# A change to a kernel

A Trainium2 kernel in Tile. Each change is traced through the code before it is run; then its result is given, and at the end why.

## The inputs

From the reference program:

~~~python
D_MODEL = 1024
BATCH = 1
SEQ = 2048
DEPTH = 1
CHUNK = 64
MEM_LEN = 256
FOX_HEADS = 8
FOX_HEAD_DIM = 64
FOX_WIDTH = FOX_HEADS * FOX_HEAD_DIM
POOL_WIDTH = D_MODEL - FOX_WIDTH
POOL_WINDOWS = (2, 4, 8, 16)
POOL_GROUPS = len(POOL_WINDOWS)
POOL_GROUP_DIM = POOL_WIDTH // POOL_GROUPS
IN_COLS = 3 * FOX_WIDTH + POOL_WIDTH + FOX_HEADS
MEM_HEADS = 4
MEM_HEAD_DIM = 128
MEM_WIDTH = MEM_HEADS * MEM_HEAD_DIM
D_FF = ((-(-8 * D_MODEL // 3) + 255) // 256) * 256
Q_BLOCK = 128
EPS = 1e-6
kernel_name = "fox_pool_hybrid_encoder"
_drawn_inputs = setup_inputs
def setup_inputs(seed: int = 0) -> dict:
    key = jax.random.key(seed)
    ks = jax.random.split(key, 24)
    f32 = jnp.float32
    D = D_MODEL
    def nrm(k, shape, fan_in):
        return jax.random.normal(k, shape, f32) * (fan_in ** -0.5)
    def gain(k, shape):
        return 1.0 + 0.05 * jax.random.normal(k, shape, f32)
    return {
        "x": jax.random.normal(ks[0], (BATCH, SEQ, D), f32),
        "mem": jax.random.normal(ks[1], (BATCH, MEM_LEN, D), f32),
        "g_mix": gain(ks[2], (DEPTH, D)),
        "w_in": nrm(ks[3], (DEPTH, D, IN_COLS), D),
        "b_forget": 3.0 + 0.5 * jax.random.normal(ks[4], (DEPTH, FOX_HEADS), f32),
        "g_q_fox": gain(ks[5], (DEPTH, FOX_HEAD_DIM)),
        "g_k_fox": gain(ks[6], (DEPTH, FOX_HEAD_DIM)),
        "w_pool": nrm(ks[7], (DEPTH, POOL_GROUPS, POOL_GROUP_DIM, POOL_GROUP_DIM), POOL_GROUP_DIM),
        "pool_scale": gain(ks[8], (DEPTH, POOL_WIDTH)),
        "w_out": nrm(ks[9], (DEPTH, D, D), D),
        "g_mem_q": gain(ks[10], (DEPTH, D)),
        "g_mem_kv": gain(ks[11], (DEPTH, D)),
        "w_mem_q": nrm(ks[12], (DEPTH, D, MEM_WIDTH), D),
        "w_mem_kv": nrm(ks[13], (DEPTH, D, 2 * MEM_WIDTH), D),
        "g_q_mem": gain(ks[14], (DEPTH, MEM_HEAD_DIM)),
        "g_k_mem": gain(ks[15], (DEPTH, MEM_HEAD_DIM)),
        "w_mem_out": nrm(ks[16], (DEPTH, MEM_WIDTH, D), MEM_WIDTH),
        "g_ffn": gain(ks[17], (DEPTH, D)),
        "w_gate_up": nrm(ks[18], (DEPTH, D, 2 * D_FF), D),
        "w_down": nrm(ks[19], (DEPTH, D_FF, D), D_FF),
    }
def setup_inputs(seed=0):
    import zlib
    import numpy as np
    out = dict(_drawn_inputs(seed))
    spreads = {}
    factors = {'g_q_fox': 6.075,
     'g_k_fox': 5.966,
     'g_mem_q': 8.0,
     'g_mem_kv': 8.0,
     'g_q_mem': 8.0,
     'g_k_mem': 8.0,
     'g_ffn': 8.0}
    for name, (base, spread) in spreads.items():
        noise = np.random.default_rng([zlib.crc32(name.encode()), seed]).standard_normal(out[name].shape)
        drawn = base * np.exp(spread * noise) if base else spread * noise
        out[name] = __import__('jax').numpy.asarray(drawn.astype(out[name].dtype))
    for name, factor in factors.items():
        out[name] = (out[name] * factor).astype(out[name].dtype)
    return out
~~~

## The kernel

This version passes the check below. Parts that the changes do not touch are left out, as marked.

~~~python
from contextlib import ExitStack
import concourse.bass as bass
import concourse.tile as tile
from concourse import mybir
from concourse.masks import make_identity
from concourse._compat import with_exitstack
F32 = mybir.dt.float32
F32R = mybir.dt.float32r
AF = mybir.ActivationFunctionType
ALU = mybir.AluOpType
AX = mybir.AxisListType
PSUM = bass.MemoryType.PSUM
# ... lines 13 to 27 left out
NF = FF // P
# ... lines 29 to 34 left out
def block_kernel(ctx: ExitStack, tc: tile.TileContext, x, xT, memT, cols, rows, w_qkvf, w_p, w_pool, w_out,
# ... lines 36 to 40 left out
    def opened(stack, name, bufs=1, **kw):
# ... lines 42 to 46 left out
    def needs(inst, *others):
        for o in others:
            tc.add_manual_dep(inst.ins, o.ins.name, mybir.DependencyInfo(mybir.DependencyClass.Sync, mybir.DependencyReason.DATA))
# ... lines 50 to 126 left out
    def x_split(tiles, qs=range(4), *after):
        for q in qs:
            n, raw = tiles[q]
            hi = xp.tile([P, 2, B], F32R, tag="xhi", name="xhi", bufs=8)
            needs(act.copy(hi[:], raw[:]), *after)
# ... lines 132 to 154 left out
    with ExitStack() as c0:
# ... lines 156 to 273 left out
        mks, msk = ([zp.tile([P, MH, P], F32, tag="st", name="mks", bufs=4) for _ in range(2)] for _ in range(2))
# ... lines 275 to 298 left out
        with ExitStack() as c1:
# ... lines 300 to 348 left out
            def to_heads(i, zr, qs):
                rows_, done = zr
                for q in qs:
                    hi, lo = (zp.tile([P, 4, P], F32R, tag="st", name=f"st{c}", bufs=4) for c in "hl")
                    tp = tpp.tile([P, 4, P], F32, tag="tp", name="tp", bufs=3)
                    for e in range(4):
                        needs(turned(tp[:, e, :], rows_[:, q, e]), done)
# ... lines 356 to 407 left out
            def cumulated():
# ... lines 409 to 419 left out
                yield
# ... lines 421 to 428 left out
                yield
# ... lines 430 to 432 left out
                yield
# ... lines 434 to 437 left out
                yield
# ... lines 439 to 494 left out
            zs = [zpp.tile([P, 2, B], F32, tag="z", name="zp", bufs=4) for _ in range(NG)]
# ... lines 496 to 506 left out
            next(cum)
# ... lines 508 to 524 left out
    def load_head(h, pl, *after):
# ... lines 526 to 533 left out
        for to, src in (*loads, (cb[:], cdr[h].partition_broadcast(P))):
            needs(sp.dma_start(to, src), *after)
        return qs, kh, kl, cb
    with xstack:
# ... lines 538 to 599 left out
        with in_order():
            mixed, mxs, wop = {}, {}, {}
            for n in range(NB + 2):
                if 0 < n < NB:
                    hs, ls = nxt
                    zs = [zpp.tile([P, 2, B], F32, tag="z", name="zp", bufs=4) for _ in range(2)]
# ... lines 606 to 618 left out
                    if n <= 3:
                        next(cum)
# ... lines 621 to 662 left out
    with ExitStack() as c0:
# ... lines 664 to 693 left out
        def score_items(unit):
# ... lines 695 to 700 left out
            for q in range(4):
# ... lines 702 to 707 left out
                for c in range(b + 1):
# ... lines 709 to 729 left out
                    yield True
# ... lines 731 to 764 left out
        def value_items(unit):
# ... lines 766 to 783 left out
            for j in range(nk):
# ... lines 785 to 790 left out
                for q in range(q0, 4):
                    t_ = turned(tp[:, q * P:(q + 1) * P], rows[:, q, j % 8 * P:(j % 8 + 1) * P])
                    if j % 8 == 0:
                        needs(t_, exps[q])
# ... lines 795 to 810 left out
                yield True
# ... lines 812 to 835 left out
        def all_scores():
            for un in units:
# ... lines 838 to 845 left out
                yield from score_items(un)
# ... lines 847 to 849 left out
        def all_values():
            for un in units:
                yield from value_items(un)
        with in_order(EN.DVE, EN.Activation, EN.Pool):
# ... lines 854 to 857 left out
            while True:
                if more and lead < LEAD:
                    n = next(sg, None)
                    more = n is not None
                    lead += more
                else:
                    n = next(vg, None)
# ... lines 865 to 874 left out
    def turn(bank, src, n, hi, lo, gain=None, after=None):
        for q in range(0, n, 4):
            tp = bank()
            for e_ in range(4):
                if after is None:
                    pe.transpose(tp[:, e_], src[:, q + e_], ident[:])
                else:
                    needs(turned(tp[:, e_], src[:, q + e_]), after)
# ... lines 883 to 904 left out
    def token_ops(ps_, j, raw, names, eng=dve):
        x11, x12, x21, x22 = raw
        for n, x_ in enumerate(raw):
            sp.dma_start(x_, hTd[2 * ps_ + n // 2][j + 4 * (n % 2)])
# ... lines 909 to 913 left out
                pool.dma_start(late_d[nm][j][:], v)
        put("x11", x11)
        put("x12", x12)
        put("x22", x22)
        tt(x22, x21, x22, ALU.add)
        tt(x21, x11, x21, ALU.subtract, eng)
        yield
        tt(x11, x22, x11, ALU.subtract)
        put("s2", x11)
        put("s1", x22)
        put("s3", x21)
        tt(x12, x12, x11, ALU.subtract, eng)
        put("s4", x12)
        yield
    LATE = 4
    def turn_normed(i, q, hn, tp, st, after=None):
        for e_ in range(4):
            src = hn[:, e_ * P:(e_ + 1) * P]
            if after is None:
                pe.transpose(tp[:, e_], src, ident[:])
            else:
                needs(turned(tp[:, e_], src), after)
        dve.tensor_tensor(out=st, in0=tp[:], in1=gffn[:, q:q + 4].unsqueeze(2).to_broadcast([P, 4, P]), op=ALU.mult)
        pool.dma_start(hTd[i // 4][q:q + 4, :, i % 4 * P:(i % 4 + 1) * P].rearrange("k p t -> p k t"), st)
    def raw_in_v(j):
        v = hp.tile([P, 4, FT], F32, tag="v", name="xraw", bufs=2)
        return [v[:, n] for n in range(4)]
    places = []
    def word_pair():
        if not places:
            places.extend(range(8))
        t_ = pair_place(places.pop(0))
        return t_[:, 0], t_[:, 1]
    def weights_raw(t, pl, tag):
        raw = pl.tile([P, KD, 2, P], F32, tag=tag, name="graw", bufs=2 if tag == "v" else 1)
        sp.dma_start(raw[:], w_gu[t].rearrange("p (k a c) -> p k a c", k=KD, a=2))
        return raw
    def weight_steps(raw, w, tie=(), pair=None, first_pair=False):
        b = {(kh, a): raw[:, 4 * kh:4 * kh + 4, a] for kh in range(2) for a in range(2)}
        quad = lambda v: v.rearrange("p (k c) -> p k c", k=4)
        sum_ = lambda n: quad(hp.tile([P, FT], F32, tag="cm", name=n, bufs=3)[:])
        def put(nm, v):
            w[nm] = hi, lo = word_pair()
            w["cast"] = act.copy(quad(hi), v)
            needs(w["cast"], *(tie if nm == "t2" else ()))
            sub_hi(quad(lo), v, quad(hi))
        def put_half(v, *names):
            parts = word_pair()
            n = len(names) * B
            hi, lo = (t_[:, :n].rearrange("p (k c) -> p k c", c=P) for t_ in parts)
            act.copy(hi, v)
            sub_hi(lo, v, hi)
            for m, nm in enumerate(names):
                w[nm] = tuple(t_[:, m * B:(m + 1) * B] for t_ in parts)
        sub = lambda o, p_, q_: dve.tensor_tensor(out=o, in0=p_, in1=q_, op=ALU.subtract)
        put("b11", b[0, 0])
        yield
        t1 = sum_("t1")
        sub(t1, b[0, 1], b[0, 0])
        t2 = sum_("t2")
        sub(t2, b[1, 1], t1)
        t4 = b[1, 0] if pair is None else b[0, 0]
        sub(t4, b[1, 0], t2)
        def halves_():
            odd = b[1, 0]
            put_half(pair, "h11", "h21")
            both = sum_("ht")
            sub(both[:, :2], odd[:, :2], pair[:, :2])
            sub(both[:, 2:], odd[:, 2:], both[:, :2])
            put_half(both, "ht1", "ht2")
            sub(odd[:, :2], odd[:, 2:], odd[:, :2])
            put_half(odd, "ht3", "h22")
            sub(pair[:, 2:], pair[:, 2:], both[:, 2:])
            put_half(pair[:, 2:], "ht4")
        if pair is not None and not first_pair:
            halves_()
        put("t2", t2)
        yield
        put("t1", t1)
        yield
        sub(b[0, 1], b[1, 1], b[0, 1])
        put("t3", b[0, 1])
        if first_pair:
            yield
            halves_()
        put("t4", t4)
        put("b22", b[1, 1])
        yield
    def weight_ops(raw, tie=(), pair=None):
        w = {}
        for _ in weight_steps(raw, w, tie, pair):
            pass
        return w
    wwp = opened(hps, "wwp")
    wdp = opened(hps, "wdp")
    last_pair = []
    def pair_place(n):
        return (last_pair[0] if n == 7 else wwp).tile([P, 2, 512], F32R, tag=f"ww{n}", name=f"ww{n}", bufs=1)
    with ExitStack() as c0:
        ptp = opened(c0, "ptp")
        h1p = opened(c0, "h1p")
        w4 = opened(c0, "w4")
        w4.tile([P, 16], F32, name="wpad")
        tk = opened(c0, "tk")
        bigp = opened(c0, "bigp", space=PSUM)
        def h1t(i):
            h1 = h1p.tile([P, D], F32, tag="h1", name="h1", bufs=6)
            sp.dma_start(h1[:], h1d[i][:])
            return h1
        h1s = {}
        def load_tile(i):
            h1s[i] = h1t(i)
            for c in (i, i + 1):
                if c < NT and c not in cats:
                    load_cat(c)
                    split_cat(c)
        def out_fox(i, a):
            h1, (hi, lo) = h1s[i], cats[i][:2]
            ps = bigp.tile([P, 512], F32, tag="mm", name="mmps", bufs=2)
            for g in range(NG):
                mm3(ps[:], (hi[:, g], lo[:, g]), wof[g, a], g == 0, g == NG - 1)
            as_ = slice(a * 512, (a + 1) * 512)
            dve.tensor_tensor(out=h1[:, as_], in0=ps[:], in1=h1[:, as_], op=ALU.add)
            if a == 1 and 1 < i < NT - 1:
                sp.dma_start(cats[i][3], h1[:].rearrange("p (k d) -> p k d", k=KD))
        def transposed(src, n, hi, lo, gain=None, tag="tp", after=None):
            turn(lambda: bigp.tile([P, 4, P], F32, tag=tag, name="tp2", bufs=2), src, n, hi, lo, gain, after)
        def query(h1, first=False, row=None):
            hT = wdp.tile([P, 2, KD, P], F32R, tag="wd", name="hT", bufs=1)
            hTh, hTl = hT[:, 0], hT[:, 1]
            def turn_row():
                for q in range(0, KD, 4):
                    tp = bigp.tile([P, 4, P], F32, tag="tp", name="tp2", bufs=2)
                    for e_ in range(q, q + 4):
                        if row is None:
                            pe.transpose(tp[:, e_ - q], h1[:, e_ * P:(e_ + 1) * P], ident[:])
                        else:
                            turned(tp[:, e_ - q], row[:, e_])
                    act.copy(hTh[:, q:q + 4], tp[:])
                    sub_hi(hTl[:, q:q + 4], tp[:], hTh[:, q:q + 4])
            if first:
                turn_row()
                junk = ptp.tile([P, D + 16], F32, tag="pm1", name="junk", bufs=1)[:, :D]
            else:
                junk = hTl.rearrange("p k t -> p (k t)")
            ms = tk.tile([P, 1], F32, tag="hms", name="hms", bufs=2)
            act.activation(junk, h1[:], AF.Square, scale=1.0 / 32.0, accum_out=ms[:])
            r = tk.tile([P, 1], F32, tag="hr", name="hr", bufs=3)
            rsqrt(r[:], ms[:])
            if not first:
                turn_row()
            return r, hTh, hTl
        def query_norm(r, hTh, hTl):
            ps = bigp.tile([P, 512], F32, tag="mm", name="mmps", bufs=2)
            for k in range(KD):
                mm3(ps[:], (hTh[:, k], hTl[:, k]), wq[k], k == 0, k == KD - 1)
            mqt = ptp.tile([P, MW + 16], F32, tag="mq", name="mq", bufs=1)
            mq = mqt[:, :MW].rearrange("p (h d) -> p h d", h=MH)
            act.activation(mqt[:, :MW], ps[:], AF.Copy, scale=r[:])
            sq = hp.tile([P, MH, P], F32, tag="cm", name="mqsq", bufs=3)
            act.activation(sq[:], mq, AF.Square)
            ms4 = tk.tile([P, MH], F32, tag="ms4", name="ms4", bufs=2)
            dve.tensor_reduce(out=ms4[:], in_=sq[:], axis=AX.X, op=ALU.add)
            r4 = tk.tile([P, MH], F32, tag="r4", name="r4", bufs=2)
            rsqrt(r4[:], ms4[:], 1.0 / P)
            done = pool.tensor_tensor(out=mq, in0=mq, in1=r4[:].unsqueeze(2).to_broadcast([P, MH, P]), op=ALU.mult)
            return viewed(ptp, "mq", MW, pool).rearrange("p (h d) -> p h d", h=MH), done
# ... lines 1081 to 1147 left out
        def token_steps():
            for j in range(4):
                yield from token_ops(0, j, raw_in_v(j), SLABS)
        todo = token_steps()
        tokens = lambda n: [next(todo, None) for _ in range(n)]
        with in_order(EN.SP):
# ... lines 1154 to 1167 left out
            for n in range(NT + 1):
# ... lines 1169 to 1172 left out
                ahead = n < 4
                i = n + 2 if ahead else n + 1
                if i < NT and i not in h1s:
                    load_tile(i)
                    if not ahead:
# ... lines 1178 to 1210 left out
                if ahead:
# ... lines 1212 to 1216 left out
                if ahead:
# ... lines 1218 to 1234 left out
            head_steps = weight_steps(head_raw, head)
            for i in range(NT - 2, NT):
                for a in range(2):
                    out_mem(i, a)
                    next(head_steps)
    with hps, ExitStack() as c0:
# ... lines 1241 to 1256 left out
        def raws_of(op, again=False):
            if op == "x22":
                return [temp("xr", op) for _ in range(4)]
            t_ = wide_temp("xr")
            return [t_[:, :FT], t_[:, FT:]] + [temp("xr", "again" if again else "sum") for _ in range(2)]
# ... lines 1262 to 1265 left out
        emptied, copied, first_casts = [], [], []
        def put_late(op, js=range(4)):
            for j in js:
# ... lines 1269 to 1272 left out
                cast = act.copy(hi, late_raw[op][j])
                needs(cast, *(emptied[:1] + first_casts if op == "x22" else copied[:1]))
                sub_hi(lo, late_raw[op][j], hi)
            if op == "x22":
                first_casts.append(cast)
        quarters = {}
        def quarter_ops(raws, *after):
# ... lines 1280 to 1283 left out
            def put(t_, j, v):
                needs(act.copy(t_[:, j], v), *after)
# ... lines 1286 to 1301 left out
        def late_tile(i):
# ... lines 1303 to 1306 left out
            def square(a):
# ... lines 1308 to 1310 left out
                needs(act.activation(bank(6), state["hv"], AF.Square, scale=1.0 / 32.0, accum_out=ms[:, a:a + 1]),
                      emptied[-1])
# ... lines 1313 to 1316 left out
            def scaled_():
                needs(act.activation(state["hv"], state["hv"], AF.Copy, scale=state["r"][:]), emptied[-1])
            def turn_(a):
                quads = lambda v: v.rearrange("p (k t) -> p k t", k=4)
                turn_normed(i, 4 * a, state["hv"], quads(bank(6)), quads(state["hv"]))
            return {(0, 0): lambda: load(0), (0, 3): lambda: square(0), (1, 0): lambda: load(1),
                    (1, 3): lambda: square(1), (2, 2): scaled_, (2, 3): lambda: turn_(1),
                    (3, 0): lambda: load(0), (3, 2): scaled_, (3, 3): lambda: turn_(0)}
        down_raw = {}
        def load_down(n):
            k, c = divmod(n, 2)
            down_raw[n] = raw = wide_temp("wdr").rearrange("p (n c) -> p n c", n=4)
            for m in range(2):
                sp.dma_start(raw[:, 2 * m:2 * m + 2], w_down[:, (2 * k + m) * P:(2 * k + m + 1) * P,
                                                             c * B:(c + 1) * B].rearrange("a p c -> p a c"))
        def down_sums(n, *after):
            k, c = divmod(n, 2)
            raw = down_raw.pop(n)
            b11, b12, b21, b22 = (raw[:, m] for m in range(4))
            sub = lambda o, p_, q_: dve.tensor_tensor(out=o, in0=p_, in1=q_, op=ALU.subtract)
            needs(sub(b11, b12, b11), *after)
            sub(b12, b22, b12)
            sub(b22, b22, b11)
            sub(b21, b21, b22)
            pool.dma_start(wsum[k][:, :, c * B:(c + 1) * B], raw)
        def act_sums(ps_, k, blocks, names):
            to = lambda nm: act_sum[ps_][k][nm]
            for nm in names:
                p_, q_, op = dict(s3=("a11", "a21", ALU.subtract), s1=("a21", "a22", ALU.add),
                                  s2=("s1", "a11", ALU.subtract), s4=("a12", "s2", ALU.subtract))[nm]
                blocks[nm] = temp(nm, "sum")
                pool.tensor_tensor(out=blocks[nm], in0=blocks[p_], in1=blocks[q_], op=op)
                pool.dma_start(to(nm)[:], blocks[nm])
        def product(ps, wop, xop, first):
            for j in range(4):
                cs = slice(j * P, (j + 1) * P)
                mm3(ps, (wop[0][:, cs], wop[1][:, cs]), ops_now[xop][j], first and j == 0, j == 3, not first)
        def quarter(ps, wop, xop, first):
            for j in range(2):
                cs = slice(j * P, (j + 1) * P)
                mm3(ps, (wop[0][:, cs], wop[1][:, cs]), quarters[xop][j], first and j == 0, j == 1, not first)
        def gate_up(ps_, between, follow, head, turned=0):
            prev = None
            blocks = {}
            add = lambda o, ps: dve.tensor_tensor(out=o, in0=ps, in1=o, op=ALU.add)
            def load_weights(t):
                raw, pair = weights_raw(t, hp, "v"), None
                if t % 2:
                    pair = fb.tile([P, 4, P], F32, tag="pair", name="pair", bufs=1)[:]
                    sp.dma_start(pair, w_gu[t - 1].rearrange("p (k a c) -> p k a c", k=KD, a=2)[:, 4:, 0])
                return raw, pair
            def middle(cur, begins):
                a, b, w = cur["a"], cur["b"], cur["w"]
                if begins:
                    product(b, w["t1"], "s1", True)
                product(a, w["t2"], "s2", False)
                cur["s2"] = temp("s2", "s2")
                copied.append(act.copy(cur["s2"], a))
                if cur["t"] == 0:
                    needs(copied[-1], *first_casts)
                    first_casts.clear()
                if not begins:
                    for job in between.get((cur["t"], 3), ()):
                        job()
                    product(b, w["t1"], "s1", True)
            def last_third(cur):
                a, b, w = cur["a"], cur["b"], cur["w"]
                product(a, w["t3"], "s3", False)
                cur["s3"] = temp("s3", "s3")
                act.copy(cur["s3"], a)
                dve.tensor_tensor(out=cur["s3"], in0=b, in1=cur["s3"], op=ALU.add)
            ahead = None if head else load_weights(0)
            for t in range(NF + 1):
                cur = None
                odd = t % 2 == 1 and t < NF
                jobs = lambda n: [job() for job in between.get((t, n), ())]
                if t < NF:
                    now, ahead = ahead, load_weights(t + 1) if t + 1 < NF else None
                    jobs(0)
                    if t == 1:
                        next(second)
                        w = w1
                    else:
                        w = weight_ops(now[0], copied[4:5] if t == 5 else (), now[1]) if now else head
# ... lines 1401 to 1413 stand in the diff
                    if t == 1:
                        last_third(prev)
                    if t < 2:
                        middle(cur, True)
                        jobs(3)
                else:
                    next(follow)
                if odd:
                    u, c0, c1 = bank(7)[:, :B], bank(3 * ((t + 1 + turned) % 2) + 2), c[:, B:]
                    s0 = prev["s1"]
                    quarter(u, w["h11"], "a11", True)
                    quarter(c0[:, :B], w["h21"], "a12", True)
                    add(s0[:, :B], u)
                    if t == 1:
                        last_third(cur)
                    quarter(c1, w["ht1"], "s1", True)
                    add(s1[:, B:], c1)
                if prev:
                    k, last = divmod(prev["t"], 2)
                    product(prev["a"], prev["w"]["t4"], "x22", False)
                    act.activation(prev["a"], prev["a"], AF.Silu)
                    dve.tensor_tensor(out=prev["s3"], in0=prev["a"], in1=prev["s3"], op=ALU.mult)
                    blocks["a22" if last else "a21"] = prev["s3"]
                    pool.dma_start(actd[prev["t"]][2 * ps_ + 1][:], prev["s3"])
                    if last:
                        act_sums(ps_, k, blocks, ("s1", "s2"))
                if odd:
                    quarter(u, w["ht2"], "s2", False)
                    add(s1[:, :B], u)
                elif not cur:
                    next(follow)
                if prev:
                    product(prev["b"], prev["w"]["b22"], "s4", False)
                    add(prev["s2"], prev["b"])
                if odd:
                    quarter(c1, w["h22"], "s4", False)
                    quarter(u, w["ht3"], "s3", False)
                    quarter(c0[:, B:], w["ht4"], "a22", True)
                    add(s1[:, :B], c1)
                    add(s0[:, B:], u)
                    add(s1[:, B:], u)
                    add(s0, c0)
                    for s_ in (s0, s1):
                        act.activation(s_, s_, AF.Silu)
                if prev:
                    dve.tensor_tensor(out=prev["s2"], in0=prev["s2"], in1=prev["s1"], op=ALU.mult)
                    blocks["a12" if last else "a11"] = prev["s2"]
                    pool.dma_start(actd[prev["t"]][2 * ps_][:], prev["s2"])
                    act_sums(ps_, k, blocks, ("s4",) if last else ("s3",))
                if cur and t > 1:
                    middle(cur, False)
                    last_third(cur)
                prev = cur
        def down(ps_, between):
            X, Y = ((0, 1, 2, 6), (3, 4, 5, 7))[::1 if ps_ == 0 else -1]
            wd = lambda a, odd: lambda k: w_down[a, (2 * k + odd) * P:(2 * k + odd + 1) * P, :]
            ad = lambda half, odd: lambda k: actd[2 * k + odd][2 * ps_ + half][:]
            ws = lambda nm: lambda k: wsum[k][:, WSUM.index(nm)]
            as_ = lambda nm: lambda k: act_sum[ps_][k][nm][:]
            products = ((ad(0, 0), wd(0, 0), X, True, "11"), (ad(0, 1), wd(0, 1), Y, True, "11"),
                        (as_("s2"), ws("t2"), X, False, "12"), (as_("s1"), ws("t1"), Y, True, "22"),
                        (as_("s3"), ws("t3"), X, False, "22"), (as_("s4"), wd(1, 1), Y, False, "12"),
                        (ad(1, 1), ws("t4"), X, False, "21"))
            outs = {}
            step, raw = 0, None
            for n, (xs, wsrc, banks, begins, to) in enumerate(products):
                ps = [bank(m) for m in banks] if begins else held[banks]
                if begins:
                    held = {**(held if n else {}), banks: ps}
                last = n == len(products) - 1
                place = lambda j: (slice((4 * (2 * ps_ + int(to[0]) - 1) + j) * P, (4 * (2 * ps_ + int(to[0]) - 1) + j + 1) * P),
                                   slice((int(to[1]) - 1) * FT, int(to[1]) * FT))
                def part(j, k, x, w):
                    mm3(ps[j], (x[0][:, j * P:(j + 1) * P], x[1][:, j * P:(j + 1) * P]), w,
                        begins and k == 0, k == NK - 1, not begins)
                def residual(j):
                    o = temp("o", "o")
                    rows_, cs = place(j)
                    sp.dma_start(o, h2d[rows_.start // P][:, cs])
                    return o
                def take(j, fresh):
                    o = outs[to][j]
                    dve.tensor_tensor(out=o, in0=ps[j], in1=o, op=ALU.add)
                    if not fresh or to == "21":
                        rows_, cs = place(j)
                        (sp if ps_ == 1 and last else pool).dma_start(out[rows_, cs], o)
# ... lines 1500 to 1515 left out
                for k in range(NK):
# ... lines 1517 to 1534 left out
                    if not last or k < NK - 1:
                        yield
                for j in range(4):
                    if ps_ == 1 and last and j == 3:
# ... lines 1539 to 1543 left out
            yield
        TAIL = 3
        with in_order(EN.SP):
# ... lines 1547 to 1549 left out
            early = {(0, 2): [lambda: put_late("x22")],
                     (1, 1): [lambda: quarter_ops(late_raw["x12"], *copied[:1]),
# ... lines 1552 to 1555 left out
            for n in range(2 * NK - 2):
                early.setdefault((n + 2, 0), []).append(lambda n=n: load_down(n))
                early.setdefault((n + 2, 2), []).append(lambda n=n: down_sums(n, emptied[-1]))
            def next_ops(j):
# ... lines 1560 to 1564 left out
                for _ in token_ops(1, j, [raw[:, n] for n in range(4)], OPS):
# ... lines 1566 to 1570 left out
            for ps_ in range(2):
# ... lines 1572 to 1577 left out
                after = down(ps_, {} if ps_ else between)
                gate_up(ps_, early if ps_ == 0 else {}, after, head if ps_ == 0 else None, ps_)
                for _ in after:
# ... lines 1581 to 1620 left out
~~~

## The check

Each version is built for the chip and then run in the instruction-level simulator with its race detector on. The run must end, and the outputs must be finite and agree with the reference within bounds. A version can fail by a data race, a semaphore race, a deadlock, NaN or inf, wrong values, a read of memory that it has not written, or a refusal by the build. The simulator fills memory that was never written with NaN and refuses most reads of bytes that still belong to an earlier tile. Tile gives a tile its slot at its first write; tiles of one tag take their slots in the order in which the code first writes them, while other ready work may be reordered; a deadlock over slots is found when the kernel is built.

## Change 1, to the kernel above

~~~diff
--- before.py
+++ after.py
@@ -1401,13 +1401,16 @@
                     jobs(1)
                     a, b, c = (bank(3 * ((t + turned) % 2) + n) for n in range(3))
                     cur = dict(t=t, w=w, a=a, b=b)
+                    if t == 0:
+                        w1 = {}
+                        second = weight_steps(ahead[0], w1, (), ahead[1], True)
+                        next(second)
                     product(a, w["b11"], "x11", True)
                     s1 = cur["s1"] = temp("s1", "s1")
                     emptied.append(act.copy(s1, a))
                     if t == 0:
-                        w1 = {}
-                        second = weight_steps(ahead[0], w1, (), ahead[1], True)
-                        for _ in range(4):
+                        needs(emptied[0], w1["cast"])
+                        for _ in range(3):
                             next(second)
                         first_casts.append(w1["cast"])
                     jobs(2)
~~~

### Trace

1. The single hunk sits in `gate_up`, inside the `t < NF` branch, at `t == 0`. It creates `w1 = {}` and the generator `second`, and runs one `next(second)` before `product(a, w["b11"], "x11", True)` instead of after the copy into `s1`. After `emptied.append(act.copy(s1, a))` it adds `needs(emptied[0], w1["cast"])`, and `for _ in range(4)` becomes `range(3)`. Touched are the tags `ww0` to `ww7`, `cm`, the raw tile under tag `v`, bank `a`, and the list `emptied`. Shapes are unchanged.

2. Is the number of generator steps kept? `weight_steps(..., True)` yields after `b11`, `t2`, `t1`, `t3`, then after the halves with `t4` and `b22`. Old: four steps at t=0 and one at t=1. New: 1+3 at t=0 and one `next(second)` at t=1. The total stays 5, and `first_casts.append(w1["cast"])` still takes the cast of `t3`.

3. Which word places are used? In pass 0 `head` has six puts without a pair, so places 0 to 5 are taken. `w1` takes `b11`→6, `t2`→7, `t1`→0, `t3`→1, then four half pairs 2 to 5, then `t4`→6, `b22`→7. That is 16 places for two values of t, two rounds of eight. No other `word_pair()` call stands between the moved step and the old position, so the same tags are first written in the same sequence.

4. Does the early `b11` cast need something that comes after the product? It goes to `ww6`, not to head's `b11` in `ww0`, and reads `ahead[0]`, loaded by `load_weights(1)` at the start of the iteration. `w1["cast"]` is at that moment the `b11` cast, set by `w["cast"] = act.copy(quad(hi), v)`. In pass 0 `emptied[0]` is the copy just appended, if the list starts empty as `emptied, copied, first_casts = [], [], []` shows. The edge is then cast of `b11` → copy of `a` into `s1`. The cast waits on no product of t=0, so no loop arises there. `t1` into `ww0` waits for `product(a, w["b11"], ...)`, which is traced before it, and `t3` into `ww1` waits for head's `t2` product in `middle`, which waits for neither. `put_late("x22")` still has `emptied[:1] + first_casts` behind it. Pass 0 holds.

5. What does the same line do in the second pass? `for ps_ in range(2)` calls `gate_up` twice. NF = 2816/128 = 22, so each call appends one entry to `emptied` for every t from 0 to 21. The list is made once, outside both the loop and `gate_up`. The printed lines clear only `first_casts` (`first_casts.clear()`); none clears or rebinds `emptied`. Lines 1572 to 1577 at the top of the loop are left out, so a reset there is not visible.

6. With the printed state, at ps_=1, t=0 the list holds 22 old entries and the new copy lands at index 22. `emptied[0]` is still the ACT copy of pass 0, t=0. `needs(inst, *others)` makes `inst` wait for `others` through `tc.add_manual_dep(inst.ins, o.ins.name, ... Sync ...)`. So pass 0's first copy is told to wait for the pass 1 cast of `b11`.

7. Can that cast ever run first? It writes a `ww` tile, tag `bufs=1`, whose slot must be released by every pass 0 tile of that tag. The product reading it goes into a PSUM bank and through `s1`, `s2` and the SiLU chain. Its raw tile is also behind pass 0's `v` tiles. Pass 0's `middle(cur, True)` does `product(a, w["t2"], "s2", False)` onto bank `a` at t=0, which must follow the read by `emptied[0]`. That product must finish before `t3`'s cast can take `ww1`. The `ww` tags then rotate in order through all of pass 0. The chain is copy(0) → product t2(0) → later pass 0 tiles → the `ww` slot of pass 1's cast → cast(1) → copy(0). That is a cycle.

8. Do other uses of the lists share this? `emptied[-1]` takes the latest entry; `emptied[:1]` and `copied[4:5]` stand as sources of waits, where an old entry is harmless. Only the new line uses an old entry as the waiter.

9. New operands: the moved step has the same ACT and DVE instructions and does not touch `a`, so no bank conflict is added.

10. Weighing: the pass 0 reordering is sound. The riskiest item is the index 0 in pass 1, which on the printed lines makes an early instruction wait on a much later one, on every schedule. The build would be expected to find no order. The remaining doubt is a possible reset in the unseen lines. Forecast: deadlock.

Verdict before the run: it deadlocks (chance of passing: 27 in 100).

### Result

The version deadlocked.

~~~text
DeadlockException: Deadlock detected!
Tile xr_15209 (needed by I-15210, InstDMACopy from kernel.py::1272) is waiting for a slot of tag 't9' of pool 'ffb' (bufs=1); all of that tag's slots are held by xr_15059.
Tile ww7_15178 (needed by I-15179, InstTensorCopy from kernel.py::957) is waiting for a slot of tag 'ww7' (without tag= or offset=, a tile's tag is its name) of pool 'ffb' (bufs=1); all of that tag's slots are held by ww7_15112.
Tile ww6_15175 (needed by I-15176, InstTensorCopy from kernel.py::957) is waiting for a slot of tag 'ww6' (without tag= or offset=, a tile's tag is its name) of pool 'wwp' (bufs=1); all of that tag's slots are held by ww6_15090.
Tile ww0_15393 (needed by I-15394, InstTensorCopy from kernel.py::957) is waiting for a slot of tag 'ww0' (without tag= or offset=, a tile's tag is its name) of pool 'wwp' (bufs=1); all of that tag's slots are held by ww0_15115.
Tile ww1_15119 (needed by I-15120, InstTensorCopy from kernel.py::957) is waiting for a slot of tag 'ww1' (without tag= or offset=, a tile's tag is its name) of pool 'wwp' (bufs=1); all of that tag's slots are held by ww1_14993.
Tile ww2_15404 (needed by I-15405, InstTensorCopy from kernel.py::957) is waiting for a slot of tag 'ww2' (without tag= or offset=, a tile's tag is its name) of pool 'wwp' (bufs=1); all of that tag's slots are held by ww2_15158.
Tile ww3_15164 (needed by I-15165, InstTensorCopy from kernel.py::964) is waiting for a slot of tag 'ww3' (without tag= or offset=, a tile's tag is its name) of pool 'wwp' (bufs=1); all of that tag's slots are held by ww3_15029.
Tile ww4_15168 (needed by I-15169, InstTensorCopy from kernel.py::964) is waiting for a slot of tag 'ww4' (without tag= or offset=, a tile's tag is its name) of pool 'wwp' (bufs=1); all of that tag's slots are held by ww4_15032.
[cut]
~~~

## Trying a fix

Steps 6 and 7 found it. ww1_15119, pass 0's t3 cast, waits on ww1_14993, head's t2 words: their product needs copy emptied[0], which pass 1 ties to its own cast. The printed message is cut. Each pass's edge must target its newly appended copy.

~~~diff
--- before.py
+++ after.py
@@ -1410,5 +1410,5 @@
                     emptied.append(act.copy(s1, a))
                     if t == 0:
-                        needs(emptied[0], w1["cast"])
+                        needs(emptied[-1], w1["cast"])
                         for _ in range(3):
                             next(second)
~~~

`emptied[-1]` is the copy appended just above, so pass 0 keeps its edge and pass 1 ties its own copy to a cast traced before it. That cast needs only the raw tile and a `ww` slot whose readers come earlier. The count stays 1+3+1 steps. A second fault could sit in pass 1, where the left-out body of `down` may affect the `v` or `ww6` slots; no printed line points to one. Chance of passing: 85 in 100.

The patched version passed the check.

The run confirms that the deadlock is gone and that no second fault shows in pass 1; the patched version was not run on a chip. The patch cures the fault by removing the backward edge. It keeps the whole change: each pass's first copy of `a` into `s1` still waits for that pass's `b11` cast. `emptied[:1]` in `put_late` only names an instruction to wait for, so it needs no mending.

## Why change 1 failed

The rule is that an instruction may be made to wait only for work that can finish before it. The code sets it in `needs(inst, *others)`, where the first argument is the waiter. Before the change, the printed uses of `emptied` put its entries only among `others`, where an entry of an earlier pass is harmless. The list's life across both calls of `gate_up` therefore did no damage.

On a chip. The build stops while the instructions are being ordered, so no program exists and nothing reaches a chip.

The trace in hindsight. The forecast was right, by the real cause. Steps 5 to 7 decided it, and they hold: one list for both calls, 22 entries per call, the new copy at index 22. Recounted: five generator steps before and after; 6 head pairs plus 10 of `w1` make 16 places; the 176 places that the first pass takes in the printed lines are a multiple of eight, so the second pass also puts `b11` in `ww6` if the left-out lines, the body of `down` among them, take no further places. The fault does not hang on which place it is: each place is reused, so that cast waits in any case for tiles of the first pass. Step 5 left open an unseen reset of `emptied`. The deadlock speaks against one, and so does the patched version, which differs only in the index and passed. The trace named no second fault, and none showed.

To carry over. When a new dependency makes an element of a list such as `emptied[0]` the waiting instruction, check whether the list outlives the call and whether the code runs again: on the second call the index may name an instruction of the first, which then waits on later work.
